# A change to a kernel

A Trainium2 kernel in Tile. Each change is traced through the code before it is run; then its result is given, and at the end why.

## The inputs

From the reference program:

~~~python
D_MODEL = 1024
BATCH = 1
SEQ = 1024
DEPTH = 1
CHUNK = 64
Q_BLOCK = 128
NORM_EPS = 1e-6
DA_HEADS = 4
DA_QK_DIM = 64
DA_V_DIM = 2 * DA_QK_DIM
DA_WIDTH = DA_HEADS * DA_V_DIM
ROPE_THETA = 500000.0
ROT_DIM = DA_QK_DIM // 4
ML_HEADS = 4
ML_DIM = 128
ML_WIDTH = ML_HEADS * ML_DIM
CONV_WIDTH = 4
MIX_WIDTH = DA_WIDTH + ML_WIDTH
D_FF = ((8 * D_MODEL // 3 + 255) // 256) * 256
DA_QK_COLS = DA_HEADS * 2 * DA_QK_DIM
IN_SIZES = (DA_QK_COLS, DA_QK_COLS, DA_WIDTH,
            ML_WIDTH, ML_WIDTH, ML_WIDTH, ML_WIDTH,
            ML_HEADS, ML_HEADS)
IN_WIDTH = sum(IN_SIZES)
kernel_name = "hybrid_diffattn_mlstm_block"
_drawn_inputs = setup_inputs
def setup_inputs(seed: int = 0) -> dict:
    key = jax.random.key(seed)
    ks = jax.random.split(key, 20)
    f32 = jnp.float32
    nrm = lambda k, shape, scale: jax.random.normal(k, shape, f32) * scale
    x = jax.random.normal(ks[0], (BATCH, SEQ, D_MODEL), f32)
    offset = jax.random.randint(ks[1], (BATCH, 1), 0, 64, dtype=jnp.int32) * CHUNK
    positions = offset + jnp.arange(SEQ, dtype=jnp.int32)[None, :]
    gate_b = jnp.stack([
        nrm(ks[2], (DEPTH, ML_HEADS), 0.1),
        jnp.broadcast_to(jnp.linspace(3.0, 6.0, ML_HEADS, dtype=f32), (DEPTH, ML_HEADS))
        + nrm(ks[3], (DEPTH, ML_HEADS), 0.01)], axis=1)
    return {
        "x": x,
        "positions": positions,
        "mix_norm_g": 1.0 + nrm(ks[4], (DEPTH, D_MODEL), 0.02),
        "w_in": nrm(ks[5], (DEPTH, D_MODEL, IN_WIDTH), D_MODEL ** -0.5),
        "da_lambda": nrm(ks[6], (DEPTH, 4, DA_QK_DIM), 0.1),
        "da_subln_g": 1.0 + nrm(ks[7], (DEPTH, DA_V_DIM), 0.02),
        "ml_conv_w": nrm(ks[8], (DEPTH, CONV_WIDTH, 2 * ML_WIDTH), CONV_WIDTH ** -0.5),
        "ml_conv_b": nrm(ks[9], (DEPTH, 2 * ML_WIDTH), 0.01),
        "ml_gate_b": gate_b,
        "ml_norm_g": 1.0 + nrm(ks[10], (DEPTH, ML_WIDTH), 0.02),
        "w_out": nrm(ks[11], (DEPTH, MIX_WIDTH, D_MODEL), MIX_WIDTH ** -0.5),
        "ffn_norm_g": 1.0 + nrm(ks[12], (DEPTH, D_MODEL), 0.02),
        "w_gate": nrm(ks[13], (DEPTH, D_MODEL, D_FF), D_MODEL ** -0.5),
        "w_up": nrm(ks[14], (DEPTH, D_MODEL, D_FF), D_MODEL ** -0.5),
        "w_down": nrm(ks[15], (DEPTH, D_FF, D_MODEL), D_FF ** -0.5),
        "final_norm_g": 1.0 + nrm(ks[16], (D_MODEL,), 0.02),
    }
def setup_inputs(seed=0):
    import zlib
    import numpy as np
    out = dict(_drawn_inputs(seed))
    spreads = {}
    factors = {'mix_norm_g': 2.697,
     'da_subln_g': 15.458,
     'ml_conv_b': 45.075,
     'ml_norm_g': 7.805,
     'ffn_norm_g': 4.541,
     'final_norm_g': 8.185}
    for name, (base, spread) in spreads.items():
        noise = np.random.default_rng([zlib.crc32(name.encode()), seed]).standard_normal(out[name].shape)
        drawn = base * np.exp(spread * noise) if base else spread * noise
        out[name] = __import__('jax').numpy.asarray(drawn.astype(out[name].dtype))
    for name, factor in factors.items():
        out[name] = (out[name] * factor).astype(out[name].dtype)
    return out
~~~

## The kernel

This version passes the check below. Parts that the changes do not touch are left out, as marked.

~~~python
from contextlib import ExitStack
import numpy as np
import concourse.bass as bass
import concourse.tile as tile
from concourse import mybir
from concourse.masks import make_identity
from concourse._compat import with_exitstack
F32 = mybir.dt.float32
F32R = mybir.dt.float32r
BF16 = mybir.dt.bfloat16
I32 = mybir.dt.int32
AF = mybir.ActivationFunctionType
ALU = mybir.AluOpType
AX = mybir.AxisListType
PSUM = bass.MemoryType.PSUM
DRAM = bass.MemoryType.DRAM
P = 128
S = 1024
NT = 8
KC = 8
FC = 22
EPS = 1e-6
NEG = -1e30
INV_FREQ = [float(v) for v in
            np.float32(500000.0) ** (-np.arange(0, 16, 2, dtype=np.float32) / np.float32(16))]
TWO_PI = (6.28125, 0.0019350051879882812, 3.019916050561733e-07)
MAGIC = 12582912.0
PI_CLAMP = 3.1415925
QK_DIM = 64 ** -0.5
ML_K = 0.5 * 128 ** -0.5
RING, RING_A, RING_F = 10, 5, 7
PB = 4
FILL = 0.36
TM0, TM1 = 6, 10
@with_exitstack
def block_kernel(ctx, tc, x, xT, pos, cols, gate_b, lam_in, w_vg, w_mo, w_m, w_qk, w_dv,
# ... lines 37 to 39 left out
    const = ctx.enter_context(tc.tile_pool(name="const", bufs=1))
    dram = ctx.enter_context(tc.tile_pool(name="dram", bufs=1, space=DRAM))
    qk_d = [[dram.tile([P, 512], F32, name=f"qk_d{p}_{t}") for t in range(NT)] for p in range(2)]
    mx_da = [dram.tile([P, 256], F32, name=f"mx_da{t}") for t in range(NT)]
    mx_db = [dram.tile([P, 256], F32, name=f"mx_db{t}") for t in range(NT)]
    mx_ml = dram.tile([P, NT, 512], F32, name="mx_ml")
    og_d = dram.tile([P, NT, 512], F32, name="og_d")
    g_d = [dram.tile([P, S], F32, name=f"g_d{f}") for f in range(FC)]
    x1_d = [dram.tile([P, S], F32, name=f"x1_d{t}") for t in range(NT)]
    h2_d = [dram.tile([P, 4, 512], F32, name=f"h2_d{a}") for a in range(2)]
    ident = const.tile([P, P], F32, name="ident")
    make_identity(nc, ident)
    colt = const.tile([P, 64], F32, name="colt")
# ... lines 53 to 56 left out
    mhalf = const.tile([P, NT], F32, name="mhalf")
    dve.memset(mhalf, -0.5)
    rstd = const.tile([P, NT], F32, name="rstd")
    rstdh = const.tile([P, NT], F32, name="rstdh")
    cosx = const.tile([P, NT, 8], F32, name="cosx")
    sinx = const.tile([P, NT, 8], F32, name="sinx")
    neglam = const.tile([P, 1], F32, name="neglam")
    def rsqrt_of(dst, src):
        pool.tensor_tensor(dst, src, mhalf[:, 0:src.shape[1]], op=ALU.pow)
    def split(hi, lo, src, eng=None):
        act.copy(hi, src)
        (eng or dve).tensor_sub(lo, src, hi.bitcast(F32))
    def split_scaled(hi, lo, src, scale):
        act.mul(hi, src, scale)
        dve.scalar_tensor_tensor(lo, src, scale, hi.bitcast(F32), op0=ALU.mult, op1=ALU.subtract)
    slots = ctx.enter_context(tc.tile_pool(name="slots", bufs=1, reuse_waits="tile"))
    ringa = ctx.enter_context(tc.tile_pool(name="ringa", bufs=RING_A, reuse_waits="tile"))
    ring_n = [0]
    def quads(name):
        return {(hl, kh, u): slots.tile([P, 4, 512], F32R, tag=f"{'AB'[u]}{hl}{kh}", name=f"{name}{hl}{kh}{u}")
                for u in range(2) for kh in range(2) for hl in range(2)}
    def ring_tile(ringb, n_all):
        i = ring_n[0] % n_all
        ring_n[0] += 1
        w = (ringa if i < RING_A else ringb).tile([P, 2, 512], F32R, tag="w", name="w")
        return w[:, 0], w[:, 1]
    def load_k(stage, ringb, src, n, k):
        st = stage.tile([P, n], F32, tag="wst", name="wst")
        sp.dma_start(st, src[:, k, :])
        h, l = (v[:, :n] for v in ring_tile(ringb, RING))
        split(h, l, st)
        return h, l
    def load_w(stage, ringb, src, n):
        return [load_k(stage, ringb, src, n, k) for k in range(KC)]
    def tok_k(ps, hT, t, w, k):
        ts = slice(t % 4 * P, (t % 4 + 1) * P)
        ah, al = (hT[hl, k // 4, t // 4][:, k % 4, ts] for hl in range(2))
        pe.matmul(ps, ah, w[k][0], start=(k == 0), stop=False)
        pe.matmul(ps, ah, w[k][1], start=False, stop=False)
        pe.matmul(ps, al, w[k][0], start=False, stop=(k == KC - 1))
    def token_major(ps, hT, t, w):
        for k in range(KC):
            tok_k(ps, hT, t, w, k)
            yield
    def chain(*gens):
        for g in gens:
            yield from g
    def drain(gen):
        for _ in gen:
            pass
    def mix(main, filler):
        due = 0.0
        for amount in main:
            due += amount
            while due >= 1.0:
                due -= 1.0
                if next(filler, 1) is not None:
                    due = 0.0
    U, L = slice(0, 64), slice(64, 128)
    def attention(pools, dv, finish, order, kbufs):
        big, work, psS, psT = pools
        kk_, qs, avs, lsums, pos_ = {}, {}, {}, {}, {}
        def prep(pr, i):
            if pr not in kk_:
                kk_[pr] = (big.tile([P, 2, S], F32R, name=f"k0_{pr}", tag="k0", bufs=kbufs),
                           big.tile([P, 2, S], F32R, name=f"k1_{pr}", tag="k1", bufs=kbufs))
            k0, k1 = kk_[pr]
            qk = work.tile([P, 512], F32, tag="qk", name="qk")
            sp.dma_start(qk, qk_d[pr][i])
            tp = psT.tile([P, 4, P], F32, tag="t", name="tqk")
            for j in range(4):
                pe.transpose(tp[:, j, :], qk[:, j * P:(j + 1) * P], ident)
            q0 = work.tile([P, 2, P], F32R, tag="q0", name="q0")
            q1 = work.tile([P, 2, P], F32R, tag="q1", name="q1")
            ql = work.tile([P, 2, P], F32R, tag="ql", name="ql")
            tq, tk = tp[:, 0:2, :], tp[:, 2:4, :]
            ts = slice(i * P, (i + 1) * P)
            act.copy(k0[U, :, ts], tk[U])
            act.copy(k1[L, :, ts], tk[L])
            act.copy(q0[U], tq[U])
            act.copy(q0[L], tq[U])
            act.copy(q1[U], tq[L])
            act.copy(q1[L], tq[L])
            dve.tensor_sub(k0[L, :, ts], tk[U], k0[U, :, ts].bitcast(F32))
            dve.tensor_sub(k1[U, :, ts], tk[L], k1[L, :, ts].bitcast(F32))
            dve.tensor_sub(ql[U], tq[U], q0[U].bitcast(F32))
            dve.tensor_sub(ql[L], tq[L], q1[L].bitcast(F32))
            qs[pr, i] = (q0, q1, ql)
            lsums[pr, i] = work.tile([P, 2, 2], F32, tag="lsum", name="lsum", bufs=4)
        def scores(pr, i, h):
# ... lines 147 to 153 left out
            for m in range(2):
                qm, km, hr = (q0, k0, U) if m == 0 else (q1, k1, L)
                s = psS.tile([P, 2, 512], F32, tag="s", name="s")
# ... lines 157 to 161 left out
                mx = work.tile([P, 1], F32, tag="mx", name="mx", bufs=4)
                sv = s[:, 0:nb, :n] if nb == 2 else s[:, 0, :n]
                dve.reduce_max(mx, sv, axis=AX.XY if nb == 2 else AX.X)
                nmx = work.tile([P, 1], F32, tag="nmx", name="nmx", bufs=4)
                dve.tensor_scalar_mul(nmx, mx, -QK_DIM)
                p = work.tile([P, S], F32, tag="p", name="p", bufs=PB)
# ... lines 168 to 170 left out
            rc = work.tile([P, 1], F32, tag="rc", name="rc", bufs=4)
            dve.reciprocal(rc, lsum[:, h, 1:2])
            c1 = work.tile([P, 1], F32, tag="c1", name="c1", bufs=4)
# ... lines 174 to 178 left out
        def transp(pr, i, h):
            av = avs.pop((pr, i, h))
            at = work.tile([P, NT, P], F32, tag="at", name="at", bufs=1)
            for j0 in range(0, i + 1, 4):
                j1 = min(j0 + 4, i + 1)
                tpa = psT.tile([P, 4, P], F32, tag="t", name="tat")
                for j in range(j0, j1):
                    pe.transpose(tpa[:, j - j0, :], av[:, j * P:(j + 1) * P], ident)
                act.copy(at[:, j0:j1, :], tpa[:, 0:j1 - j0, :])
            return at
        def values(pr, i, h, at):
            hh = 2 * pr + h
            po = psT.tile([P, 4, P], F32, tag="t", name="to")
            for j in range(i + 1):
                pe.matmul(po[:, 0, :], at[:, j, :], dv[:, j, hh * P:(hh + 1) * P],
                          start=(j == 0), stop=(j == i))
            ob = work.tile([P, P], F32, tag="ob", name="ob", bufs=4)
            dve.tensor_copy(ob, po[:, 0, :])
            pos_[pr, i, h] = ob
            if h == 0:
                return
            ssq = work.tile([P, 2], F32, tag="ssq", name="ssq")
            for h in range(2):
                junk = work.tile([P, P], BF16, tag="junk", name="junk")
                act.activation(junk, pos_[pr, i, h], AF.Square, accum_out=ssq[:, h:h + 1])
            l0 = lsums[pr, i][:, :, 0]
            l2 = work.tile([P, 2], F32, tag="l2", name="l2")
            dve.tensor_mul(l2, l0, l0)
            dve.tensor_scalar_mul(l2, l2, EPS)
            vv = work.tile([P, 2], F32, tag="vv", name="vv")
            dve.scalar_tensor_tensor(vv, ssq, 1.0 / P, l2, op0=ALU.mult, op1=ALU.add)
            ff = work.tile([P, 2], F32, tag="ff", name="ff")
            rsqrt_of(ff, vv)
            finish[pr](i, [pos_.pop((pr, i, h)) for h in range(2)], ff)
        prepped, last = set(), None
        def need(u):
            if u[:2] not in prepped:
                prepped.add(u[:2])
                with tc.high_priority():
                    prep(*u[:2])
        need(order[0])
        yield order[0], 0
        for x_, u in enumerate(order):
            with tc.high_priority():
                scores(*u)
            yield u, 0
            if x_ + 1 < len(order):
                need(order[x_ + 1])
            if last:
                with tc.high_priority():
                    at = transp(*last)
                yield u, 1
                with tc.high_priority():
                    values(*last, at)
            yield u, 2
            last = u
        with tc.high_priority():
            at = transp(*last)
        yield last, 1
        with tc.high_priority():
            values(*last, at)
    pman = ctx.enter_context(tc.manual_schedule(engines={pe.engine}))
    with ExitStack() as pa:
        hT = quads("hT")
        stage = pa.enter_context(tc.tile_pool(name="stage", bufs=3, reuse_waits="tile"))
        ring = pa.enter_context(tc.tile_pool(name="ringb", bufs=RING - RING_A, reuse_waits="tile"))
        def qk_tiles(pr, psd, work, w, tiles):
            for t in tiles:
                ps = psd.tile([P, 512], F32, tag="d", name="dqk")
                yield from token_major(ps, hT, t, w)
                qt = work.tile([P, 8, 64], F32, tag="qt", name="qt")
                act.mul(qt.rearrange("p a b -> p (a b)"), ps, rstd[:, t:t + 1])
                x1, x2 = qt[:, :, 0:8], qt[:, :, 8:16]
                cb_ = cosx[:, t].unsqueeze(1).broadcast_to([P, 8, 8])
                sb_ = sinx[:, t].unsqueeze(1).broadcast_to([P, 8, 8])
                r = [work.tile([P, 8, 8], F32, tag=f"r{u}", name=f"r{u}") for u in range(4)]
                dve.tensor_tensor(r[0], x1, cb_, op=ALU.mult)
                dve.tensor_tensor(r[1], x2, sb_, op=ALU.mult)
                dve.tensor_tensor(r[2], x2, cb_, op=ALU.mult)
                dve.tensor_tensor(r[3], x1, sb_, op=ALU.mult)
                dve.tensor_sub(x1, r[0], r[1])
                dve.tensor_add(x2, r[2], r[3])
                sp.dma_start(qk_d[pr][t], qt.rearrange("p a b -> p (a b)"))
        with ExitStack() as pm:
            big = pm.enter_context(tc.tile_pool(name="ml_big", bufs=1, side="right"))
            work = pm.enter_context(tc.tile_pool(name="ml_work", bufs=2, side="right"))
            psd = pm.enter_context(tc.tile_pool(name="psd", bufs=4, space=PSUM))
            psm = pm.enter_context(tc.tile_pool(name="psm", bufs=4, space=PSUM))
            ssq = big.tile([P, NT], F32, name="ssq")
            junk = big.tile([P, S], BF16, name="junk")
            po_, wo_ = [], []
            for t in range(NT):
                pool_, tg = (psd, "d") if t < 4 else (psm, "m")
                po_.append(pool_.tile([P, 512], F32, tag=tg, name=f"po{t}"))
            xtags = (("qkT0", 2), ("qkT1", 2), ("n2", 1), ("ogh", 1), ("qkT0", 2), ("qkT1", 2), ("acc", 1),
                     ("n2", 1))
            for k in range(KC):
                st = work.tile([P, S], F32, tag="z", name="xst")
# ... lines 277 to 286 left out
            for t in range(NT):
                xt = work.tile([P, S], F32, tag=xtags[t][0], name="xt", bufs=xtags[t][1])
# ... lines 289 to 296 left out
            for t in range(NT):
                og = work.tile([P, 512], F32, tag="qt", name="og")
                act.activation(og, po_[t], AF.Tanh, scale=rstdh[:, t:t + 1])
                sp.dma_start(og_d[:, t, :], og)
            V = big.tile([P, NT, 4, 129], F32, name="V")
            pool.memset(V[:, :, :, 128:129], 1.0)
            G = big.tile([P, 2, NT, 4], F32, name="G")
            gb = big.tile([P, 8], F32, name="gb")
            sp.dma_start(gb, gate_b.partition_broadcast(P))
            def vg_out(b, t, ps):
                act.mul(V[:, t, 2 * b:2 * b + 2, 0:P],
                        ps[:, 0:256].rearrange("p (h e) -> p h e", e=P), rstd[:, t:t + 1])
                dve.scalar_tensor_tensor(G[:, b, t, :], ps[:, 256:260], rstd[:, t:t + 1],
                                         gb[:, 4 * b:4 * b + 4], op0=ALU.mult, op1=ALU.add)
            for b_ in range(2):
                wv = load_w(stage, ring, w_vg[b_], 260)
                for t in range(NT):
                    ps = psd.tile([P, 512], F32, tag="d", name="dvg")
                    drain(token_major(ps[:, :260], hT, t, wv))
                    vg_out(b_, t, ps)
            pi = big.tile([P, NT], I32, name="pi")
            sp.dma_start(pi, pos)
            pf = big.tile([P, NT], F32, name="pf")
            dve.tensor_copy(pf, pi)
            ang = big.tile([P, NT, 8], F32, name="ang")
            for j in range(8):
                dve.tensor_scalar_mul(ang[:, :, j], pf, INV_FREQ[j])
            kk = big.tile([P, NT, 8], F32, name="kk")
# ... lines 325 to 333 left out
            lv = big.tile([P, 2, 2, 64], F32, name="lv")
            sp.dma_start(lv, lam_in.partition_broadcast(P))
            lp = big.tile([P, 2, 64], F32, name="lp")
            dve.tensor_mul(lp, lv[:, :, 0, :], lv[:, :, 1, :])
            ls = big.tile([P, 2], F32, name="ls")
            dve.reduce_sum(ls, lp, axis=AX.X)
            le = big.tile([P, 2], F32, name="le")
# ... lines 341 to 345 left out
            ones = big.tile([P, P], F32, name="ones")
            pool.memset(ones, 1.0)
            maskb = big.tile([P, 4, P], BF16, name="maskb")
# ... lines 349 to 351 left out
            identb = big.tile([P, P], BF16, name="identb")
            dve.tensor_copy(identb, ident)
            e127 = big.tile([P, P], F32, name="e127")
            pool.affine_select(e127, ones, pattern=[[0, P]], compare_op=ALU.is_equal,
                               fill=0.0, base=-127, channel_multiplier=1)
            sel = work.tile([36, 4, P], F32, tag="w", name="sel")
# ... lines 358 to 362 left out
            selr = big.tile([36, 4, P], F32R, name="selr")
            dve.tensor_copy(selr, sel)
            rbc = big.tile([P, S], F32, name="rbc")
            mhl = big.tile([36, NT * P], F32R, name="mhl")
            gcol = big.tile([P, 3, NT, 4], F32, name="gcol")
            acol, mcol, bcol = gcol[:, 0], gcol[:, 1], gcol[:, 2]
            wi = big.tile([P, NT, 4], F32, name="wi")
            dec = big.tile([P, NT, 4], F32, name="dec")
            wk = big.tile([P, NT, 4], F32, name="wk")
            enm = big.tile([P, NT, 4], F32, name="enm")
            def gates():
                for hf in range(2):
                    pr_ = psm.tile([P, 512], F32, tag="m", name="rb")
                    dg = work.tile([P, 4, P], F32, tag="kt", name="dg")
# ... lines 377 to 382 left out
                lfp = big.tile([P, NT * 4], F32, name="lfp")
                fx = G[:, 1].rearrange("p c h -> p (c h)")
                ee = big.tile([P, NT * 4], F32, name="ee")
                z1 = big.tile([P, NT * 4], F32, name="z1")
                z2 = big.tile([P, NT * 4], F32, name="z2")
# ... lines 388 to 400 left out
                irow = work.tile([4, NT, P], F32, tag="n2", name="irow", bufs=1)
                frow = work.tile([4, NT, P], F32, tag="ogh", name="frow", bufs=1)
                lf3 = lfp.rearrange("p (c h) -> p c h", h=4)
                for src, dst in ((G[:, 0], irow), (lf3, frow)):
                    for hf in range(2):
                        tp = psm.tile([P, 512], F32, tag="m", name="tg")
# ... lines 407 to 410 left out
                rst = work.tile([4, NT, P], F32, tag="acc", name="rst", bufs=1)
                dve.memset(rst, 1.0)
                dve.memset(rst[:, :, 0:1], 0.0)
                brow = work.tile([4, NT, P], F32, tag="z", name="brow")
# ... lines 415 to 421 left out
                zr = work.tile([36, NT * P], F32, tag="z", name="zr")
# ... lines 423 to 428 left out
                tcol = psm.tile([P, 512], F32, tag="m", name="tcol")
# ... lines 430 to 435 left out
                pl = psm.tile([P, 512], F32, tag="m", name="pl")
                pe.matmul(pl[:, 0:64], e127, gcol[:, 1:3].rearrange("p q c h -> p (q c h)"),
                          start=True, stop=True)
                last = big.tile([P, 2, NT, 4], F32, name="last")
                dve.tensor_copy(last.rearrange("p q c h -> p (q c h)"), pl[:, 0:64])
                mpv = big.tile([P, NT, 4], F32, name="mpv")
# ... lines 442 to 454 left out
            def qk_head(h, w):
                out_ = []
                for j in range(2):
                    pss = [psd.tile([P, 512], F32, tag="d", name=f"dm{u}") for u in range(2)]
# ... lines 459 to 468 left out
                    z = work.tile([P, S + 3], F32, tag="z", name="z")
# ... lines 470 to 474 left out
                    acc = work.tile([P, S], F32, tag="acc", name="acc", bufs=1)
# ... lines 476 to 481 left out
                    qT_ = work.tile([P, S], F32, tag=f"qkT{j}", name=f"qkT{j}")
# ... lines 483 to 485 left out
            def ml_scores(h, g, qT, kT):
                gs = slice(g * 512, (g + 1) * 512)
                nm = psm.tile([P, 512], F32, tag="m", name="nm")
                pe.matmul(nm, selr[:, h, :], mhl[:, gs], start=True, stop=False)
                pe.matmul(nm, identb, maskb.rearrange("p c t -> p (c t)"), start=False, stop=True)
                w = work.tile([P, 4, P], F32, tag="w", name="w")
# ... lines 492 to 495 left out
                pK = psm.tile([P, 512], F32, tag="m", name="pK")
                pS = psm.tile([P, 512], F32, tag="m", name="pS")
# ... lines 498 to 503 left out
                kt = work.tile([P, 4, P], F32, tag="kt", name="kt")
                dve.tensor_tensor(kt, pK.rearrange("p (c t) -> p c t", t=P),
                                  wk[:, g * 4:g * 4 + 4, h:h + 1].broadcast_to([P, 4, P]), op=ALU.mult)
                sc = work.tile([P, 4, P], F32, tag="sc", name="sc")
# ... lines 508 to 510 left out
            def ml_chunk(h, cc, qT, kt, sc, n2, Cp):
# ... lines 512 to 514 left out
                if cc < NT - 1:
                    pU = psm.tile([P, 512], F32, tag="m", name="pU")
                    pe.matmul(pU[:, 0:129], kt[:, c, :], V[:, cc, h, :], start=True, stop=True)
                    Cn = work.tile([P, 129], F32, tag="C", name="C", bufs=3)
# ... lines 519 to 523 left out
                if cc > 0:
                    pI = psm.tile([P, 512], F32, tag="m", name="pI")
                    pe.matmul(pI[:, 0:129], qT[:, cs], Cp, start=True, stop=True)
                    tmp = work.tile([P, 129], F32, tag="tmp", name="tmp")
                    act.mul(tmp, pI[:, 0:129], wi[:, cc, h:h + 1])
                pN = psm.tile([P, 512], F32, tag="m", name="pN")
# ... lines 530 to 535 left out
            def mlstm(h, r):
                qT, kT = mqk.pop(h)
                n2 = work.tile([P, NT, 129], F32, tag="n2", name="n2", bufs=1)
# ... lines 539 to 547 left out
                sq8 = work.tile([P, NT], F32, tag="sq8", name="sq8")
                for c in range(NT):
                    act.activation(junk[:, 0:P], n2[:, c, 0:P], AF.Square, accum_out=sq8[:, c:c + 1])
                den = work.tile([P, NT], F32, tag="den", name="den")
# ... lines 552 to 556 left out
                fh = work.tile([P, NT], F32, tag="fh", name="fh")
                rsqrt_of(fh, den)
                ogh = work.tile([P, NT, P], F32, tag="ogh", name="ogh", bufs=1)
# ... lines 560 to 573 left out
            for h in range(2):
                f_ = qk_tiles(0, psd, work, wq, range(4 * h, 4 * h + 4))
                mix(mlstm(h + 2, 32 / 12), f_)
                drain(f_)
        pq = ctx.enter_context(ExitStack())
        dvp = pq.enter_context(tc.tile_pool(name="dvp", bufs=1, side="right", reuse_waits="tile"))
        dv = dvp.tile([P, NT, 512], F32, name="dv")
        big = pq.enter_context(tc.tile_pool(name="at_big", bufs=1, side="right", reuse_waits="tile"))
        work = pq.enter_context(tc.tile_pool(name="at_work", bufs=2, side="right", reuse_waits="tile"))
        pps = ctx.enter_context(ExitStack())
        psd = pps.enter_context(tc.tile_pool(name="psd2", bufs=2, space=PSUM, reuse_waits="tile"))
        psS = pq.enter_context(tc.tile_pool(name="psS", bufs=2, space=PSUM, reuse_waits="tile"))
        psT = pq.enter_context(tc.tile_pool(name="psT", bufs=2, space=PSUM, reuse_waits="tile"))
        qkw = pa.enter_context(tc.tile_pool(name="qkw", bufs=2, reuse_waits="tile"))
        def dv_tiles(w, tiles):
            for t in tiles:
                ps = psd.tile([P, 512], F32, tag="d", name="ddv")
                yield from token_major(ps, hT, t, w)
                act.mul(dv[:, t, :], ps, rstd[:, t:t + 1])
        ready, waiting = [], []
        def finish0(i, po, ff):
            mt = work.tile([P, 2, P], F32, tag="mt0", name="mt0", bufs=1)
            for h in range(2):
                dve.tensor_scalar_mul(mt[:, h, :], po[h], ff[:, h:h + 1])
            sp.dma_start(mx_da[i], mt.rearrange("p h e -> p (h e)"))
        def finish1(i, po, ff):
            mt = work.tile([P, 2, P], F32, tag="mt0", name="mt1", bufs=1)
            for h in range(2):
                dve.tensor_scalar_mul(mt[:, h, :], po[h], ff[:, h:h + 1])
            sp.dma_start(mx_db[i], mt.rearrange("p h e -> p (h e)"))
            waiting.append(i)
        order = [(p, i, h) for p in range(2) for i in range(NT) for h in range(2)]
        head, tail = order[:12], order[12:]
        late = [(0, 6, 0), (0, 6, 1), (0, 7, 0), (1, 0, 0), (0, 7, 1), (1, 0, 1)]
        rest = [u for u in order if u[0] == 1 and u not in late]
        order = order[:12] + late + rest
        steps = attention((big, work, psS, psT), dv, (finish0, finish1), order, 2)
        wd = load_w(stage, ring, w_dv, 512)
        drain(dv_tiles(wd, range(0, 2)))
        wo = {}
        def load_wo(u):
            for kh in range(2):
                for hl in range(2):
                    wo[hl, kh, u] = slots.tile([P, 4, 512], F32R, tag=f"{'AB'[u]}{hl}{kh}", name="wo")
            for k in (4, 5, 6, 7, 0, 1, 2, 3):
                st = stage.tile([P, 512], F32, tag="wst", name="wost")
                sp.dma_start(st, w_out[:, k, u * 512:(u + 1) * 512])
                split_scaled(wo[0, k // 4, u][:, k % 4], wo[1, k // 4, u][:, k % 4], st, gwo[:, k:k + 1])
        def late_fill():
            yield from dv_tiles(wd, range(2, NT))
            wq1 = load_w(stage, ring, w_qk[1], 512)
            yield from qk_tiles(1, psd, qkw, wq1, range(0, 4))
            load_wo(0)
            yield from qk_tiles(1, psd, qkw, wq1, range(4, NT))
            load_wo(1)
        f_ = late_fill()
        due, done = 0.0, False
        while not done:
            u, st = next(steps)
            due += FILL * (u[1] + 3)
            while due >= 1.0 and not done:
                due -= 1.0
                done = next(f_, 1) is not None
    h2p = ctx.enter_context(tc.tile_pool(name="h2p", bufs=1, reuse_waits="tile"))
    h2r = [h2p.tile([P, 4, 512], F32, name=f"h2r{g}", tag=f"h2r{g}") for g in range(2)]
    b12, b22 = h2r
    pb = ctx.enter_context(ExitStack())
    bw = pb.enter_context(tc.tile_pool(name="b_work", bufs=2, reuse_waits="tile"))
    H, hst, late_c = {}, [], []
    def t_slices(c):
        cs = slice(c * P, (c + 1) * P)
        p1, p2 = b12[:, :, cs], b22[:, :, cs]
        tt = bw.tile([P, 4, P], F32, tag="tt", name="tt", bufs=1)
        dve.tensor_sub(tt, p1, hst[0][:, :, cs])
        split(H["t1"][0][:, :, cs], H["t1"][1][:, :, cs], tt)
        dve.tensor_sub(p1, p2, p1)
        split(H["t3"][0][:, :, cs], H["t3"][1][:, :, cs], p1)
        split(H["b22"][0][:, :, cs], H["b22"][1][:, :, cs], p2)
    def t_sums(cs):
        pool.tensor_tensor(hst[0][:, :, cs], hst[0][:, :, cs], b12[:, :, cs], op=ALU.add)
        pool.tensor_tensor(hst[1][:, :, cs], hst[1][:, :, cs], hst[0][:, :, cs], op=ALU.subtract)
    def h2_out(i, h2, ps_tile):
        for g in range(2):
            tp = ps_tile()
            for j in range(4):
                pe.transpose(tp[:, j, :], h2[:, (4 * g + j) * P:(4 * g + j + 1) * P], ident)
            if i < 4:
                dst = bw.tile([P, 4, P], F32, tag="tt", name="ht", bufs=1)
            else:
                dst = h2r[g][:, :, (i - 4) * P:(i - 3) * P]
            if g == 0:
                dve.tensor_tensor(dst, tp, gffn[:, 0:4].unsqueeze(2).broadcast_to([P, 4, P]), op=ALU.mult)
            else:
                for j in range(4):
                    act.mul(dst[:, j], tp[:, j], gffn[:, 4 + j:5 + j])
            if i < 4:
                sp.dma_start(h2_d[g][:, :, i * P:(i + 1) * P], dst)
        if i >= 4:
            if hst:
                t_slices(i - 4)
            else:
                late_c.append(i - 4)
    def d_tile():
        return psd.tile([P, 4, P], F32, tag="d", name="td")
    def out_proj():
        prev = nxt = None
        def load(i):
            mt = bw.tile([P, 8, P], F32, tag="mt", name="mt", bufs=1)
            mf = mt.rearrange("p h e -> p (h e)")
            sp.dma_start(mf[:, 0:256], mx_da[i])
            sp.dma_start(mf[:, 256:512], mx_db[i])
            sp.dma_start(mf[:, 512:1024], mx_ml[:, i, :])
            x1 = bw.tile([P, S], F32, tag="x1", name="x1")
            sp.dma_start(x1, x[i * P:(i + 1) * P, :])
            return [i, x1, mt, {}, 0]
        def poll():
            nonlocal nxt
            if nxt is None:
                if ready:
                    nxt = load(ready.pop(0))
                return
            nxt[4] += 1
            if nxt[4] in (TM0, TM1):
                g = 1 if nxt[4] == TM0 else 0
                tp = d_tile()
                for j in range(4):
                    pe.transpose(tp[:, j, :], nxt[2][:, 4 * g + j, :], ident)
                nxt[3][g] = [v.rearrange("p (j e) -> p j e", e=P) for v in ring_tile(None, RING_A)]
                split(*nxt[3][g], tp)
        while True:
            poll()
            if nxt is None or nxt[4] < TM1:
                yield 0 if nxt is None else None
                continue
            (i, x1, _, mm, _), nxt = nxt, None
            for u in range(2):
                us = slice(u * 512, (u + 1) * 512)
                ps = psd.tile([P, 512], F32, tag="d", name="dwo")
                for n_, k in enumerate((4, 5, 6, 7, 0, 1, 2, 3)):
                    mh, ml = (v[:, k % 4, :] for v in mm[k // 4])
                    wh, wl = (wo[hl, k // 4, u][:, k % 4] for hl in range(2))
                    pe.matmul(ps, mh, wh, start=(n_ == 0), stop=False)
                    pe.matmul(ps, mh, wl, start=False, stop=False)
                    pe.matmul(ps, ml, wh, start=False, stop=(n_ == KC - 1))
                    poll()
                    if n_ == KC - 1:
                        dve.tensor_add(x1[:, us], ps, x1[:, us])
                    yield
                if u == 0 and prev:
                    h2_out(*prev, d_tile)
                    prev = None
                if u == 0 and i == NT - 1:
                    for n, g in (("b11", 0), ("b21", 1)):
                        H[n] = [slots.tile([P, 4, 512], F32R, tag=f"A{hl}{g}", name=n) for hl in range(2)]
                        for q in range(4):
                            split(H[n][0][:, q], H[n][1][:, q], hst[g][:, q])
                    t_sums(slice(0, 384))
            ssq = bw.tile([P, 1], F32, tag="ssq2", name="ssq2")
            sp.dma_start(x1_d[i], x1)
            h2 = bw.tile([P, S], F32, tag="h2", name="h2", bufs=1)
            act.activation(h2, x1, AF.Square, accum_out=ssq)
            dve.tensor_scalar(ssq, ssq, 1.0 / S, EPS, op0=ALU.mult, op1=ALU.add)
            rs = bw.tile([P, 1], F32, tag="rs", name="rs")
            rsqrt_of(rs, ssq)
            dve.tensor_scalar_mul(h2, x1, rs)
            prev = (i, h2)
            if i == NT - 1:
                out_last.append(prev)
                return
    out_last = []
    f_ = out_proj()
    for u, st in steps:
        if st == 0:
            ready += waiting
            waiting.clear()
        due += FILL * (u[1] + 3)
        while due >= 1.0:
            due -= 1.0
            if next(f_) == 0:
                due = 0.0
    ready += waiting
    pq.close()
    wst = ctx.enter_context(tc.tile_pool(name="wst", bufs=2, side="right", reuse_waits="tile"))
    phb = ExitStack()
    hpb = phb.enter_context(tc.tile_pool(name="hpb", bufs=1, side="right", reuse_waits="tile"))
    for n in ("t1", "t3", "b22"):
        H[n] = [hpb.tile([P, 4, 512], F32R, name=f"{n}{hl}") for hl in range(2)]
    phs = ExitStack()
    hs = phs.enter_context(tc.tile_pool(name="hst", bufs=1, side="right", reuse_waits="tile"))
    for g in range(2):
        hst.append(hs.tile([P, 4, 512], F32, name=f"hst{g}"))
        sp.dma_start(hst[g], h2_d[g])
    for c in late_c:
        t_slices(c)
    drain(f_)
    pps.close()
    psg = ctx.enter_context(tc.tile_pool(name="psg", bufs=2, space=PSUM, reuse_waits="tile"))
    def mul12(ps, w, h, first):
        for k in range(4):
            ks = slice(k * P, (k + 1) * P)
            sk = dict(skip_group_check=not first)
            pe.matmul(ps, w[0][:, ks], h[0][:, k, :], start=first and k == 0, stop=False, **sk)
            pe.matmul(ps, w[0][:, ks], h[1][:, k, :], start=False, stop=False, **sk)
            pe.matmul(ps, w[1][:, ks], h[0][:, k, :], start=False, stop=k == 3, **sk)
    ringc = None
    def wsplit(src):
        h, l = ring_tile(ringc, RING_F if ringc else RING_A)
        split(h, l, src)
        return h, l
    sgs = {}
    def bank(q):
        return psg.tile([P, 512], F32, tag=f"g{q}", name=f"g{q}")
    def unit(j, m, seq):
        st = wst.tile([P, 4, 512], F32, tag="st", name="st")
        sp.dma_start(st, w_gu[j, m])
        a11, a12, a21, a22 = (st[:, q] for q in range(4))
        s1 = s2 = u2 = u3 = c22 = c21 = None
        bk = {}
        for step in seq:
            if step == 1:
                bk[0] = bank(0)
                mul12(bk[0], wsplit(a11), H["b11"], True)
            elif step == 5:
                s1 = fw[0].tile([P, 512], F32, tag="s1", name="s1")
                dve.tensor_add(s1, a21, a22)
                bk[3] = bank(3)
                mul12(bk[3], wsplit(s1), H["t1"], True)
            elif step == 6:
                s2 = fw[0].tile([P, 512], F32, tag="s2", name="s2")
                dve.tensor_sub(s2, s1, a11)
                bk[1] = bank(1)
                mul12(bk[1], wsplit(s2), H["t2"], True)
                dve.tensor_add(u2, u2, bk[1])
            elif step == 7:
                dve.tensor_sub(a11, a11, a21)
                bk[2] = bank(2)
                mul12(bk[2], wsplit(a11), H["t3"], True)
                u3 = fw[0].tile([P, 512], F32, tag="u3", name="u3")
                dve.tensor_add(u3, u2, bk[2])
                c22 = u3
                dve.tensor_add(c22, u3, bk[3])
            elif step == 2:
                mul12(bk[0], wsplit(a12), H["b21"], False)
            elif step == 4:
                mul12(bk[2], wsplit(a22), H["t4"], False)
                c21 = fw[0].tile([P, 512], F32, tag="c21", name="c21")
                dve.tensor_add(c21, u2, bk[2])
            elif step == 3:
                dve.tensor_sub(s2, a12, s2)
                mul12(bk[3], wsplit(s2), H["b22"], False)
                dve.tensor_add(u2, u2, bk[3])
            if step == 1:
                yield
                u2 = fw[0].tile([P, 512], F32, tag="u2", name="u2")
                act.copy(u2, bk[0])
            else:
                yield
        res = (bk[0], u2, c21, c22)
        if m == 0:
            sg = h2p.tile([P, 4, 512], F32, tag=f"h2r{j % 2}", name="sg")
            for q, c in enumerate(res):
                act.activation(sg[:, q], c, AF.Tanh, scale=0.5)
                dve.scalar_tensor_tensor(sg[:, q], sg[:, q], 1.0, c, op0=ALU.add, op1=ALU.mult)
            sgs[j] = sg
        else:
            sg = sgs.pop(j)
            for q, c in enumerate(res):
                dve.tensor_mul(sg[:, q], sg[:, q], c)
                sp.dma_start(g_d[2 * j + q // 2][:, (q % 2) * 512:(q % 2 + 1) * 512], sg[:, q])
    seq0 = (1, 2, 5, 6, 7, 4, 3)
    fw = []
    two = [unit(0, m, seq0) for m in range(2)]
    for u in two:
        next(u)
    h2_out(*out_last[0], lambda: psg.tile([P, 4, P], F32, tag="g3", name="th2l"))
    t_sums(slice(384, 512))
    for n, g in (("t2", 0), ("t4", 1)):
        H[n] = [slots.tile([P, 4, 512], F32R, tag=f"B{hl}{g}", name=n) for hl in range(2)]
        for q in range(4):
            split(H[n][0][:, q], H[n][1][:, q], hst[g][:, q])
    phs.close()
    pb.close()
    pfw = ctx
    fw.append(pfw.enter_context(tc.tile_pool(name="f_work", bufs=2, reuse_waits="tile")))
    ringc = pfw.enter_context(tc.tile_pool(name="ringc", bufs=RING_F - RING_A, reuse_waits="tile"))
    for _ in range(len(seq0)):
        for u in two:
            next(u, None)
    for j in range(1, FC // 2):
        for m in range(2):
            drain(unit(j, m, (1, 5, 6, 7, 2, 4, 3)))
    phb.close()
    f2 = ctx.enter_context(tc.tile_pool(name="f2", bufs=1, side="right", reuse_waits="tile"))
    fg = f2.tile([P, S], F32, name="fg")
    sp.dma_start(fg, fng.partition_broadcast(P))
    for hf in range(2):
        ys = [[psg.tile([P, 512], F32, tag=f"g{t}", name=f"y{t}{c}") for c in range(2)] for t in range(4)]
        xs = []
        for t in range(4):
            xs.append(f2.tile([P, S], F32, tag=f"xs{t}", name=f"xs{t}"))
            sp.dma_start(xs[t], x1_d[hf * 4 + t])
        def load_f(f):
            ws = wst.tile([P, 4, 512], F32, tag="st", name="ws")
            sp.dma_start(ws[:, 0:2].rearrange("p a b -> p (a b)"), w_dn[f])
            sp.dma_start(ws[:, 2], g_d[f][:, hf * 512:(hf + 1) * 512])
            tg = ("A{}0", "B{}0", "A{}1", "B{}1")[f % 4]
            h, l = (slots.tile([P, 4, 512], F32R, tag=tg.format(hl), name="fhl") for hl in range(2))
            for q in range(2):
                split_scaled(h[:, q], l[:, q], ws[:, q], 0.5)
            split(h[:, 2], l[:, 2], ws[:, 2])
            return h, l
        def mm_f(f, t, rr, cs):
            h, l = rr
            tt = slice(t * P, (t + 1) * P)
            gh, gl = h[:, 2, tt], l[:, 2, tt]
            for c in cs:
                pe.matmul(ys[t][c], gh, h[:, c], start=f == 0, stop=False)
                pe.matmul(ys[t][c], gh, l[:, c], start=False, stop=False)
            for c in cs:
                pe.matmul(ys[t][c], gl, h[:, c], start=False, stop=f == FC - 1)
        for f in range(FC - 4):
            rr = load_f(f)
            for t in range(4):
                mm_f(f, t, rr, (0, 1))
        rrs = [load_f(f) for f in range(FC - 4, FC)]
        for t in range(4):
            yt = xs[t]
            ssq = f2.tile([P, 2], F32, tag="ssq", name="ssqf", bufs=2)
            jk = f2.tile([P, S], BF16, tag="jk", name="jk", bufs=2)
            for c in range(2):
                for n_, rr in enumerate(rrs):
                    mm_f(FC - 4 + n_, t, rr, (c,))
                cs = slice(c * 512, (c + 1) * 512)
                dve.tensor_add(yt[:, cs], yt[:, cs], ys[t][c])
                act.activation(jk[:, cs], yt[:, cs], AF.Square, accum_out=ssq[:, c:c + 1])
                dve.tensor_mul(yt[:, cs], yt[:, cs], fg[:, cs])
            s2 = f2.tile([P, 1], F32, tag="s2", name="s2f", bufs=2)
            dve.tensor_scalar(s2, ssq[:, 0:1], ssq[:, 1:2], 1.0 / S, op0=ALU.add, op1=ALU.mult)
            dve.tensor_scalar_add(s2, s2, EPS)
            rf = f2.tile([P, 1], F32, tag="rf", name="rf", bufs=2)
            rsqrt_of(rf, s2)
            i = hf * 4 + t
            act.mul(yt[:, 0:512], yt[:, 0:512], rf)
            sp.dma_start(out[i * P:(i + 1) * P, 0:512], yt[:, 0:512])
            dve.tensor_scalar_mul(yt[:, 512:S], yt[:, 512:S], rf)
            sp.dma_start(out[i * P:(i + 1) * P, 512:S], yt[:, 512:S])
_OUT_SHAPE = (1024, 1024)
def _chunks(w):
    k, n = w.shape
    return w.reshape(k // P, P, n).transpose(1, 0, 2)
# ... lines 924 to 933 left out
    dq, dk, dv, mq, mk, mv, mo = (wc[:, :, i * 512:(i + 1) * 512] for i in range(7))
# ... lines 935 to 956 left out
def kernel(**inputs):
# ... lines 958 to 961 left out
    for name, v in _layout(**inputs).items():
        v = np.ascontiguousarray(v)
        arrays[f"in_{name}"] = v
        args.append(nc.dram_tensor(f"in_{name}", v.shape, mybir.dt.from_np(v.dtype),
                                   kind="ExternalInput").ap())
    args.append(nc.dram_tensor("out_0", _OUT_SHAPE, F32, kind="ExternalOutput").ap())
# ... lines 968 to 972 left out
~~~

## The check

Each version is built for the chip and then run in the instruction-level simulator with its race detector on. The run must end, and the outputs must be finite and agree with the reference within bounds. A version can fail by a data race, a semaphore race, a deadlock, NaN or inf, wrong values, a read of memory that it has not written, or a refusal by the build. The simulator fills memory that was never written with NaN and refuses most reads of bytes that still belong to an earlier tile. Tile gives a tile its slot at its first write; tiles of one tag take their slots in the order in which the code first writes them, while other ready work may be reordered; a deadlock over slots is found when the kernel is built. The race detector takes semaphore waits and drains, with what follows from them, as order. Queue order serves between TensorE's matmuls and transposes, except in the row-tile case below; on another engine it does not order a compute instruction's write after an earlier compute instruction's read, whatever the distance. It also counts as data races, when nothing orders them, two engines on one PSUM bank and 32-partition quadrant, reads included; two matmuls from different row tiles of one tiling mode into one bank and quadrant; and two Pool instructions in which different Q7 cores both read or both write the same 16 partitions, the cores being counted from each operand's start partition. A wait on an engine's compute instruction covers its earlier compute instructions. Most reads of SBUF or PSUM bytes last written under another tensor's name are refused, padding included.

## Change 1, to the kernel above

~~~diff
--- before.py
+++ after.py
@@ -31,7 +31,9 @@
 RING, RING_A, RING_F = 10, 5, 7
 PB = 4
 FILL = 0.36
-TM0, TM1 = 6, 10
+TM0, TM1, TH = 6, 10, 3
+ORDER = ((0, 0), (0, 1), (0, 2), (0, 3), (0, 4), (1, 0), (0, 5), (1, 1), (1, 2), (0, 6), (1, 3), (0, 7),
+         (1, 4), (1, 5), (1, 6), (1, 7))
 @with_exitstack
 def block_kernel(ctx, tc, x, xT, pos, cols, gate_b, lam_in, w_vg, w_mo, w_m, w_qk, w_dv,
                  w_out, w_gu, w_dn, fng, out):
@@ -602,14 +604,13 @@
                 dve.tensor_scalar_mul(mt[:, h, :], po[h], ff[:, h:h + 1])
             sp.dma_start(mx_db[i], mt.rearrange("p h e -> p (h e)"))
             waiting.append(i)
-        order = [(p, i, h) for p in range(2) for i in range(NT) for h in range(2)]
-        head, tail = order[:12], order[12:]
-        late = [(0, 6, 0), (0, 6, 1), (0, 7, 0), (1, 0, 0), (0, 7, 1), (1, 0, 1)]
-        rest = [u for u in order if u[0] == 1 and u not in late]
-        order = order[:12] + late + rest
+        order = [(p, i, h) for p, i in ORDER for h in range(2)]
         steps = attention((big, work, psS, psT), dv, (finish0, finish1), order, 2)
         wd = load_w(stage, ring, w_dv, 512)
-        drain(dv_tiles(wd, range(0, 2)))
+        next(steps)
+        drain(dv_tiles(wd, range(0, 1)))
+        next(steps)
+        drain(dv_tiles(wd, range(1, 2)))
         wo = {}
         def load_wo(u):
             for kh in range(2):
@@ -639,7 +640,7 @@
     b12, b22 = h2r
     pb = ctx.enter_context(ExitStack())
     bw = pb.enter_context(tc.tile_pool(name="b_work", bufs=2, reuse_waits="tile"))
-    H, hst, late_c = {}, [], []
+    H, hst, late_c, td_pool = {}, [], [], [psd]
     def t_slices(c):
         cs = slice(c * P, (c + 1) * P)
         p1, p2 = b12[:, :, cs], b22[:, :, cs]
@@ -674,7 +675,7 @@
             else:
                 late_c.append(i - 4)
     def d_tile():
-        return psd.tile([P, 4, P], F32, tag="d", name="td")
+        return td_pool[0].tile([P, 4, P], F32, tag="d", name="td")
     def out_proj():
         prev = nxt = None
         def load(i):
@@ -717,25 +718,28 @@
                     pe.matmul(ps, ml, wh, start=False, stop=(n_ == KC - 1))
                     poll()
                     if n_ == KC - 1:
-                        dve.tensor_add(x1[:, us], ps, x1[:, us])
+                        with tc.high_priority():
+                            dve.tensor_add(x1[:, us], ps, x1[:, us])
+                    if n_ == TH and u == 1 and prev:
+                        h2_out(*prev, d_tile)
+                        prev = None
                     yield
-                if u == 0 and prev:
-                    h2_out(*prev, d_tile)
-                    prev = None
                 if u == 0 and i == NT - 1:
                     for n, g in (("b11", 0), ("b21", 1)):
                         H[n] = [slots.tile([P, 4, 512], F32R, tag=f"A{hl}{g}", name=n) for hl in range(2)]
                         for q in range(4):
                             split(H[n][0][:, q], H[n][1][:, q], hst[g][:, q])
-                    t_sums(slice(0, 384))
+                    for c in range(3):
+                        t_sums(slice(c * P, (c + 1) * P))
             ssq = bw.tile([P, 1], F32, tag="ssq2", name="ssq2")
             sp.dma_start(x1_d[i], x1)
-            h2 = bw.tile([P, S], F32, tag="h2", name="h2", bufs=1)
-            act.activation(h2, x1, AF.Square, accum_out=ssq)
-            dve.tensor_scalar(ssq, ssq, 1.0 / S, EPS, op0=ALU.mult, op1=ALU.add)
-            rs = bw.tile([P, 1], F32, tag="rs", name="rs")
-            rsqrt_of(rs, ssq)
-            dve.tensor_scalar_mul(h2, x1, rs)
+            with tc.high_priority():
+                h2 = bw.tile([P, S], F32, tag="h2", name="h2", bufs=1)
+                act.activation(h2, x1, AF.Square, accum_out=ssq)
+                dve.tensor_scalar(ssq, ssq, 1.0 / S, EPS, op0=ALU.mult, op1=ALU.add)
+                rs = bw.tile([P, 1], F32, tag="rs", name="rs")
+                rsqrt_of(rs, ssq)
+                dve.tensor_scalar_mul(h2, x1, rs)
             prev = (i, h2)
             if i == NT - 1:
                 out_last.append(prev)
@@ -753,6 +757,8 @@
                 due = 0.0
     ready += waiting
     pq.close()
+    px = ExitStack()
+    td_pool[0] = px.enter_context(tc.tile_pool(name="psx", bufs=2, space=PSUM, reuse_waits="tile"))
     wst = ctx.enter_context(tc.tile_pool(name="wst", bufs=2, side="right", reuse_waits="tile"))
     phb = ExitStack()
     hpb = phb.enter_context(tc.tile_pool(name="hpb", bufs=1, side="right", reuse_waits="tile"))
@@ -766,6 +772,7 @@
     for c in late_c:
         t_slices(c)
     drain(f_)
+    px.close()
     pps.close()
     psg = ctx.enter_context(tc.tile_pool(name="psg", bufs=2, space=PSUM, reuse_waits="tile"))
     def mul12(ps, w, h, first):
@@ -787,7 +794,7 @@
         st = wst.tile([P, 4, 512], F32, tag="st", name="st")
         sp.dma_start(st, w_gu[j, m])
         a11, a12, a21, a22 = (st[:, q] for q in range(4))
-        s1 = s2 = u2 = u3 = c22 = c21 = None
+        s1 = u2 = u3 = c22 = c21 = None
         bk = {}
         for step in seq:
             if step == 1:
@@ -799,10 +806,9 @@
                 bk[3] = bank(3)
                 mul12(bk[3], wsplit(s1), H["t1"], True)
             elif step == 6:
-                s2 = fw[0].tile([P, 512], F32, tag="s2", name="s2")
-                dve.tensor_sub(s2, s1, a11)
+                dve.tensor_sub(s1, s1, a11)
                 bk[1] = bank(1)
-                mul12(bk[1], wsplit(s2), H["t2"], True)
+                mul12(bk[1], wsplit(s1), H["t2"], True)
                 dve.tensor_add(u2, u2, bk[1])
             elif step == 7:
                 dve.tensor_sub(a11, a11, a21)
@@ -819,8 +825,8 @@
                 c21 = fw[0].tile([P, 512], F32, tag="c21", name="c21")
                 dve.tensor_add(c21, u2, bk[2])
             elif step == 3:
-                dve.tensor_sub(s2, a12, s2)
-                mul12(bk[3], wsplit(s2), H["b22"], False)
+                dve.tensor_sub(s1, a12, s1)
+                mul12(bk[3], wsplit(s1), H["b22"], False)
                 dve.tensor_add(u2, u2, bk[3])
             if step == 1:
                 yield
@@ -845,17 +851,19 @@
     two = [unit(0, m, seq0) for m in range(2)]
     for u in two:
         next(u)
-    h2_out(*out_last[0], lambda: psg.tile([P, 4, P], F32, tag="g3", name="th2l"))
+    with tc.high_priority():
+        h2_out(*out_last[0], lambda: psg.tile([P, 4, P], F32, tag="g3", name="th2l"))
+    pb.close()
+    fw.append(ctx.enter_context(tc.tile_pool(name="f_work", bufs=2, reuse_waits="tile")))
+    ringc = ctx.enter_context(tc.tile_pool(name="ringc", bufs=RING_F - RING_A, reuse_waits="tile"))
+    for u in two:
+        next(u)
     t_sums(slice(384, 512))
     for n, g in (("t2", 0), ("t4", 1)):
         H[n] = [slots.tile([P, 4, 512], F32R, tag=f"B{hl}{g}", name=n) for hl in range(2)]
         for q in range(4):
             split(H[n][0][:, q], H[n][1][:, q], hst[g][:, q])
     phs.close()
-    pb.close()
-    pfw = ctx
-    fw.append(pfw.enter_context(tc.tile_pool(name="f_work", bufs=2, reuse_waits="tile")))
-    ringc = pfw.enter_context(tc.tile_pool(name="ringc", bufs=RING_F - RING_A, reuse_waits="tile"))
     for _ in range(len(seq0)):
         for u in two:
             next(u, None)
@@ -891,18 +899,19 @@
                 pe.matmul(ys[t][c], gh, l[:, c], start=False, stop=False)
             for c in cs:
                 pe.matmul(ys[t][c], gl, h[:, c], start=False, stop=f == FC - 1)
-        for f in range(FC - 4):
+        n_last = 2 + hf
+        for f in range(FC - n_last):
             rr = load_f(f)
             for t in range(4):
                 mm_f(f, t, rr, (0, 1))
-        rrs = [load_f(f) for f in range(FC - 4, FC)]
+        rrs = [load_f(f) for f in range(FC - n_last, FC)]
         for t in range(4):
             yt = xs[t]
             ssq = f2.tile([P, 2], F32, tag="ssq", name="ssqf", bufs=2)
             jk = f2.tile([P, S], BF16, tag="jk", name="jk", bufs=2)
             for c in range(2):
                 for n_, rr in enumerate(rrs):
-                    mm_f(FC - 4 + n_, t, rr, (c,))
+                    mm_f(FC - n_last + n_, t, rr, (c,))
                 cs = slice(c * 512, (c + 1) * 512)
                 dve.tensor_add(yt[:, cs], yt[:, cs], ys[t][c])
                 act.activation(jk[:, cs], yt[:, cs], AF.Square, accum_out=ssq[:, c:c + 1])
~~~

### Trace

1. The diff, in order.
   - Constants: `TH = 3`, and `ORDER` of 16 (pair, tile) entries.
   - `order` is built from `ORDER`. Two `next(steps)` now come before and between the drains of dv tiles 0 and 1. This touches `qk_d`, `kk_`, `dv` and the filler `f_`.
   - `td_pool` and `d_tile`: transposes go to `psd` or to a later pool.
   - `out_proj`: `h2_out` moves into the k loop at `n_ == TH and u == 1`; the add and norm get high priority; `t_sums` is split into three column blocks.
   - `px`/`psx`: two PSUM banks, tag d, closed before `pps`.
   - `unit`: s1 replaces s2.
   - `pb.close()`, `f_work`, `ringc` and one extra `next(u)` move before the t2/t4 splits.
   - The down projection gets `n_last = 2 + hf`.

2. The new order, K side. Scores of (p, i) use K columns of tiles 0..i of pair p. In `ORDER`, pair 0 goes 0,1,2,3,4,5,6,7 and pair 1 goes 0..7, each increasing. `kbufs` is 2, so both pairs' k0 and k1 are held at once. This part closes.

3. The new order, source side. `prep` runs `sp.dma_start(qk, qk_d[pr][i])`. For pair 0 the tiles are written by `f_ = qk_tiles(0, psd, work, wq, range(4 * h, 4 * h + 4))` and `drain(f_)` for h = 0, 1, before `attention` starts. For pair 1 the only printed writer is `qk_tiles(1, ...)` inside `late_fill`, which is pulled by the loop. Is each pair 1 tile written before its `prep`? Calls to the filler have to be counted.

4. Filler side. `token_major` yields once per k, 8 per tile. `dv_tiles(wd, range(2, NT))` has 6 tiles, so calls 1 to 48 are its matmuls. Call 49 finishes dv tile 7, loads wq1 and issues k = 0 of `qk_tiles` tile 0. That tile's eight yields are calls 49 to 56. Its `sp.dma_start(qk_d[pr][t], ...)` stands after the `yield from`, so it is issued in call 57. Tile 1 follows in call 65, tile 2 in 73, tile 3 in 81.

5. Loop side. Each step adds `FILL * (u[1] + 3)`, and one call is made per whole unit, so the calls made equal the floor of the running sum. The two early `next(steps)` use up the first yield and `(order[0], 0)` without adding anything. Then:
   - x = 0 has one yield left: 1.08.
   - x = 1: 3 × 1.08, total 4.32.
   - tile 1, six yields of 1.44: 12.96.
   - tile 2, six of 1.80: 23.76.
   - tile 3, six of 2.16: 36.72.
   - x = 8, (0,4,0), three of 2.52: 44.28.
   - x = 9, (0,4,1), status 0: 46.80, so 46 calls made.

6. On the next resume at x = 9, `need(order[x_ + 1])` takes order[10] = (1,0,0). It is not in `prepped`, so `prep(1, 0)` runs and reads `qk_d[1][0]`. Only 46 calls have been made, and the write is issued in call 57. Could a step between make up the 11 calls? No: the loop body only calls `next(f_, 1)` while `due >= 1.0`, and the drains before the loop cover only dv tiles 0 and 1. At call 46 the filler is still in dv tile 7. `high_priority` cannot help: the reader comes first in the traced program, so Tile's dependency tracking can give it no earlier writer, and the later write becomes the one that has to follow the read.

7. Comparison with the earlier order. There `prep(1, 0)` came at x = 14 after status 0. The sum was 6.48 + 8.64 + 10.80 + 12.96 + 15.12 + 17.28 + 19.44 + 3.60 = 94.32, so 94 calls, above 57. The count is therefore consistent with a passing version, and the new order moves the reader ahead of the writer.

8. The other pair 1 tiles. (1,1) is needed at x = 13 status 0: 51.84 + 6.48 + 8.64 + 2.88 = 69.84, above 65. (1,2) at x = 15: 75.60 + 4.32 + 1.44 = 81.36, above 73. (1,3) at x = 19: 95.04 + 9.72 + 3.24 = 108.0, above 81. Only tile (1,0) is early.

9. The dv side. dv tile 2 is finished in call 9 and first read by `values(0,2,0)` at x = 5 after 12.96 + 5.40 + 3.60 = 21.96. dv 3 (call 17) is read after 34.56. dv 4 (call 25) is later still. dv 0 is drained before the loop. These close.

10. PSUM. Through the attention phase psd2, psS and psT take 2 + 4 + 2 = 8 banks. `pq.close()` frees 6 and psx takes 2. `px.close()` and `pps.close()` precede psg's 8. In the k loop at u = 1, while `td_pool[0]` is psd, `ps` holds one d slot while the td tiles pass through the other. Each td is read by `dve` or `act` without needing `ps`, so taking slots from a free pool can proceed. This rests on the pool and not on a fixed rotation.

11. `unit`. Step 6 forms s2 in s1 after `wsplit(s1)` of step 5 has read it. Step 3 reads it as s2 and overwrites it; Tile orders these reuses. In `seq0` the second `next(u)` runs the u2 copy and then step 2, which needs `H["b21"]`, set in `out_proj`. t2 and t4 are needed only at steps 6 and 4, after their splits. `pb.close()` comes after the last `bw` use, `t_slices` inside `h2_out`; `t_sums` uses only hst and b12.

12. Down projection. `rrs` holds 2 or 3 loads over four rotating tags, and start and stop still sit at f = 0 and f = 21. This closes.

13. Weighing. The one fault found is certain on every schedule: `prep(1, 0)` loads `qk_d[1][0]`, a DRAM tile that nothing has written, 11 filler calls too early. The forecast is a read of never-written memory. The build may object to the read of a tile without a slot, or the NaN fill may be what is reported, but the cause is the same read.

Verdict before the run: it reads memory that it has not written, or goes out of bounds (chance of passing: 4 in 100).

### Result

The version produced NaN or inf.

~~~text
NonfiniteError: qk_d1_0_68 has 65536 nan elements, 100%
~~~

## Trying a fix

Step 6 found this: qk_d1_0_68 is qk_d[1][0], and 65536 elements are its whole 128 by 512. (1, 0) must follow (0, 5). The same slip stands in out_proj: for i = 7, t_sums reads b12's columns 256:384 before h2_out(6), moved to u = 1, writes them.

~~~diff
--- before.py
+++ after.py
@@ -33,5 +33,5 @@
 FILL = 0.36
 TM0, TM1, TH = 6, 10, 3
-ORDER = ((0, 0), (0, 1), (0, 2), (0, 3), (0, 4), (1, 0), (0, 5), (1, 1), (1, 2), (0, 6), (1, 3), (0, 7),
+ORDER = ((0, 0), (0, 1), (0, 2), (0, 3), (0, 4), (0, 5), (1, 0), (1, 1), (1, 2), (0, 6), (1, 3), (0, 7),
          (1, 4), (1, 5), (1, 6), (1, 7))
 @with_exitstack
@@ -730,4 +730,5 @@
                         for q in range(4):
                             split(H[n][0][:, q], H[n][1][:, q], hst[g][:, q])
+                if u == 1 and i == NT - 1:
                     for c in range(3):
                         t_sums(slice(c * P, (c + 1) * P))
~~~

prep(1, 0) now comes at x = 11 after 63 filler calls, past call 57; (1, 1) comes after 73, past 65, and (1, 2) after 81, past 73. Later counts stay. t_sums now follows h2_out(6), while the b11 and b21 splits still precede it. h2_out(3) falls near out_proj call 86 of about 113, before h2_d is loaded. No tile is added; a slot deadlock or an unseen race remains possible. Chance of passing: 82 in 100.

The patched version passed the check.

The pass confirms that the two hunks together suffice; neither was tested alone, and the patched version was not run on a chip. Both cure: each write now precedes its read in the program. Given up are (1, 0)'s place before (0, 5), and the early `t_sums` of blocks 0 and 1, which could have stayed at `u == 0`. The order still rests on `FILL` and the counts, with no guard in `need`.

## Why change 1 failed

The deciding rule comes from the check, which fails a read of memory not yet written: a load must stand after the matching store in the traced program. Before the change, `order` together with the `FILL` counts kept it for pair 1.

The second fault falls under the same rule: before the change `h2_out` stood at the end of `u == 0`, ahead of `t_sums`; the change moved it into `u == 1`, behind them.

A chip would be harmed too, since the load fetches whatever DRAM holds and pair 1 attends with it (not run).

The trace in hindsight. Step 6 decided it, on the counts of steps 4 and 5; recounted, these hold, as do the sums of steps 7 to 9. The result settles the doubt in step 13: the NaN fill is what is reported.

A second fault was missed. Step 11 noted that `t_sums` uses hst and b12, but no step asked when `b12[:, :, 256:384]` is written once `h2_out` has moved. The patched version removes this by running all three `t_sums` blocks at the end of `u == 1` (effect not run by itself). The tile swap in `ORDER` left the counts from (1, 1) on above their stores. Space and the left-out lines decided nothing.

To carry over. When a change reorders consumers fed by a generator that is pulled by a fractional budget, count the calls made before each first read against the call that issues the matching write. When a producer such as `h2_out` is moved later, check every reader of its columns as well.
